# A change to a kernel

A Trainium2 kernel in raw Bass for eight cores. Each change is traced through the code before it is run; then its result is given, and at the end why.

## The inputs

From the reference program:

~~~python
D_MODEL = 1024
BATCH = 8
SEQ = 2048
DEPTH = 1
N_MEM = 256
EPS = 1e-6
MLA_HEADS = 8
MLA_NOPE = 64
MLA_ROPE = 32
MLA_V = 64
MLA_Q_RANK = 384
MLA_KV_RANK = 256
ROPE_THETA = 10000.0
Q_BLOCK = 128
GLA_HEADS = 4
GLA_DK = 64
GLA_DV = 128
GLA_GATE_RANK = 16
GLA_TAU = 16.0
GLA_CHUNK = 64
X_HEADS = 4
X_DH = 128
D_FF = 2816
N_BRANCH = 3
IN_WIDTHS = (MLA_Q_RANK, MLA_KV_RANK, MLA_ROPE,
             GLA_HEADS * GLA_DK, GLA_HEADS * GLA_DK, GLA_HEADS * GLA_DV, GLA_GATE_RANK, GLA_HEADS * GLA_DV,
             X_HEADS * X_DH,
             N_BRANCH * D_MODEL)
D_IN = (MLA_Q_RANK + MLA_KV_RANK + MLA_ROPE + 2 * GLA_HEADS * GLA_DK + 2 * GLA_HEADS * GLA_DV
        + GLA_GATE_RANK + X_HEADS * X_DH + N_BRANCH * D_MODEL)
kernel_name = "hybrid_mla_gla_xattn_macaron"
def setup_inputs(seed: int = 0) -> dict:
    key = jax.random.key(seed)
    ks = iter(jax.random.split(key, 40))
    L, D, F = DEPTH, D_MODEL, D_FF
    def w(shape, fan_in):
        return jax.random.normal(next(ks), shape, jnp.float32) * (fan_in ** -0.5)
    def gain(shape):
        return 1.0 + 0.05 * jax.random.normal(next(ks), shape, jnp.float32)
    def bias(shape, s=0.1):
        return s * jax.random.normal(next(ks), shape, jnp.float32)
    x = jax.random.normal(next(ks), (BATCH, SEQ, D), jnp.float32)
    mem = jax.random.normal(next(ks), (BATCH, N_MEM, D), jnp.float32)
    start = jax.random.randint(next(ks), (BATCH, 1), 0, 4096, dtype=jnp.int32)
    positions = (start + jnp.arange(SEQ, dtype=jnp.int32)[None, :]).astype(jnp.int32)
    return {
        "x": x, "mem": mem, "positions": positions,
        "ffn1_norm": gain((L, D)), "ffn1_wg": w((L, D, F), D), "ffn1_wu": w((L, D, F), D), "ffn1_wd": w((L, F, D), F),
        "mix_norm": gain((L, D)), "mem_norm": gain((L, D)),
        "w_in": w((L, D, D_IN), D), "gate_bias": bias((L, N_BRANCH, D)),
        "mla_q_norm": gain((L, MLA_Q_RANK)),
        "mla_w_uq": w((L, MLA_Q_RANK, MLA_HEADS * (MLA_NOPE + MLA_ROPE)), MLA_Q_RANK),
        "mla_kv_norm": gain((L, MLA_KV_RANK)),
        "mla_w_ukv": w((L, MLA_KV_RANK, MLA_HEADS * (MLA_NOPE + MLA_V)), MLA_KV_RANK),
        "mla_w_o": w((L, MLA_HEADS * MLA_V, D), MLA_HEADS * MLA_V),
        "gla_w_a2": w((L, GLA_GATE_RANK, GLA_HEADS * GLA_DK), GLA_GATE_RANK),
        "gla_b_a": bias((L, GLA_HEADS * GLA_DK)),
        "gla_o_norm": gain((L, GLA_DV)),
        "gla_w_o": w((L, GLA_HEADS * GLA_DV, D), GLA_HEADS * GLA_DV),
        "x_w_kv": w((L, D, 2 * X_HEADS * X_DH), D),
        "x_w_o": w((L, X_HEADS * X_DH, D), X_HEADS * X_DH),
        "w_out": w((L, D, D), D),
        "ffn2_norm": gain((L, D)), "ffn2_wg": w((L, D, F), D), "ffn2_wu": w((L, D, F), D), "ffn2_wd": w((L, F, D), F),
        "final_norm": gain((D,)),
    }
~~~

## The kernel

This version passes the check below. Parts that the changes do not touch are left out, as marked.

~~~python
import math
import numpy as np
import concourse.bass as bass
import concourse.mybir as mybir
from concourse.bass_utils import run_bass_kernel_spmd
F32 = mybir.dt.float32
BF16 = mybir.dt.bfloat16
I32 = mybir.dt.int32
AF = mybir.ActivationFunctionType
ALU = mybir.AluOpType
D = 1024
S = 2048
# ... lines 13 to 15 left out
TT = 512
NT = S // TT
ND = DFF // 128
# ... lines 19 to 29 left out
PARTS = ((0, 4), (4, 3), (7, 4), (11, 4), (15, 3), (18, 4))
WIDE = ((0, 6), (6, 6), (12, 6), (18, 4))
JOINT = {1: (0, 1, 2), 2: (2, 3)}
CLOSING = (0, 1, 2)
MZ_END = (3, 0, 1)
NRING = 7
def norm_steps(w, t):
    return [("sq", w, t, c) for c in range(8)] + [("on", w, t)] + [("nm", w, t, c) for c in range(8)]
def down_steps(f, s, t):
    return [("dn", f, s, c, t) for c in range(8)]
def joint(pace, f, side):
    for s in range(1, len(PARTS) - 1):
        base, ns = PARTS[s]
        for j in range(base, base + ns):
            for t in JOINT[f]:
                pace.put(("gu", f, j, t))
                for x in side[:1]:
                    pace.all(x)
                side = side[1:]
        for t in JOINT[f]:
            pace.all(down_steps(f, s, t))
    assert not side
def closing_runs(f, w, order):
    s = len(PARTS) - 1
    base, ns = PARTS[s]
    return ([("gu", f, j, t) for t in order for j in range(base, base + ns)], [x for t in order for x in down_steps(f, s, t)],
            [x for t in order for x in norm_steps(w, t)])
def wide_steps(f, t):
    o = []
    for s, (base, ns) in enumerate(WIDE):
        o += [("gx", f, j, t) for j in range(base, base + ns)]
# ... lines 61 to 82 stand in the diff
            + [("uk", t, j) for j in range(2)] + [("lo", t, "q")] + [("uk", t, j) for j in (2, 3)] + [("uv", t, i) for i in range(4)])
def query_steps(t, heads):
    return [("q", t, h) for h in heads]
def gates_steps(t):
    return ([("gv", t, 0), ("ga", t), ("gv", t, 1), ("gv", t, 2), ("ge", t), ("gv", t, 3)]
            + [("gq", t, p) for p in range(2)] + [("gk", t, p) for p in range(2)] + [("kt", t)])
def chunk_steps(t):
    o = [("cha", t, 0), ("chd", t, 0)]
    for i in range(4):
        o.append(("cho", t, i))
        if i < 3:
# ... lines 94 to 123 left out
def cost(step):
    k = step[0]
    if k in ("gu", "gw", "gx"):
        return 16
    if k in ("dn", "dx"):
        return (PARTS if k == "dn" else WIDE)[step[2]][1]
# ... lines 130 to 139 left out
    if k in ("on", "cha", "chd", "chn", "xs", "sc"):
# ... lines 141 to 144 left out
    if k == "dg":
        return (1, 1, 0.5)[step[3]]
    if k == "lo":
        return 1
    return 0
OPS = {"xa": "cS", "xr": "le", "xn": "L", "gu": "sL", "gw": "LsLL", "gx": "tLL", "dn": "L", "dx": "L", "sq": "cL", "on": "le", "nm": "L", "const": "L" * 14,
       "rope": "M" * 7, "rope1": "M" * 5, "rope2": "nS", "mq": "c", "mo": "le", "mn": "M" * 8, "mk": "c", "mv": "c",
       "tl": "MMMMMLLL", "q": "cL", "sc": "e", "nrm": "leL", "ga": "eellXX", "ge": "eeeeSS", "gq": "LL", "gk": "L", "kt": "L", "xq": "L",
       "cha": "L", "chd": "SSSS", "cho": "c", "chn": "leL", "xs": "e", "xv": "leL", "gr": "tLM", "out": "L", "dh": "Mc", "zr": "le",
       "zs": "M"}
# ... lines 155 to 162 stand in the diff
        return "cc" if by_act(step) else "LL"
    if k == "ls":
        return "ccL" if step[2] == "kv" else "ccLc"
    if k == "lo":
        return "leMM" if step[2] == "kv" else "leMMM"
    if k == "dg":
        return "eSS" if step[3] == 1 else "eS"
    if k == "mz":
        return "tL" if step[3] == 2 else "tLL"
    return OPS.get(k, "")
def needs(step):
    k, t, i = step[0], (*step, 0)[1], step[-1]
    if k == "pv":
        d = i - 4 * t
        return [("sc", *step[1:]) if d < 0 else ("dg", t, step[2], (0, 1, 2, 1)[d]), ("uv", t, 3)]
    if k in ("sc", "dg"):
        return [("q", t, step[2]), ("uk", t, step[2] // 2), ("tl", t), ("nm", "n", t - 1, 7) if t else ("nm", "u", CLOSING[-1], 7)]
    if k == "nrm":
        return [("pv", t, i, 4 * t + 2), ("q", t, 7)] + ([("mz", t - 1, *MZ_END)] if t else [("dn", 1, len(PARTS) - 1, 7, 2)])
# ... lines 182 to 188 stand in the diff
        return [("ls", t, i)]
    if k in ("uk", "uv"):
        return [("lo", t, "kv")]
    if k == "q":
        return [("lo", t, "q")]
    if k == "ga":
        return [("tl", t)]
    if k == "gu":
        if t == 2:
            return [("nm", "n", i, 7)] + ([("nm", "z", 1, 7)] if step[2] == 0 else [])
        return [("nm", "x", i, 7) if i >= 2 else ("xn", i, 7)]
    if k == "gx":
        before = {(1, 3): ("nm", "x", 3, 7), (2, 0): ("nm", "u", 3, 7), (2, 1): ("nm", "z", 0, 7)}[t, i]
# ... lines 202 to 208 stand in the diff
    if k == "kv":
        return [("nm", "u", t, 7)] + ([("out", t - 1, 7), ("nm", "n", t - 1, 3)] if t else []) + ([("gx", 2, ND - 1, 0)] if t == 3 else [])
    if k == "gv" and i == 0:
        return [("lo", t, "q")]
    if k == "xq":
        return [("kt", t)] + ([("xv", t, i - 2)] if i >= 2 else [])
    if k == "gq":
        return [("ge", t)]
    if k == "kt":
        return [("gk", t, 1)]
# ... lines 219 to 224 left out
    if k == "chn":
        return [("cho", t, i)] + ([("mz", t - 1, 3, 1, 1)] if t else [("dn", 1, len(PARTS) - 1, 7, 0)])
# ... lines 227 to 230 left out
    if k == "gr":
        return [("chn", t, 3), ("xv", t, 3), ("nm", "u", t, 7)]
    if k == "mz":
        return [[("nrm", t, 7), ("gr", t, 3)], [("gr", t, 3)], [("xv", t, 3), ("gr", t, 3)]][step[3]]
    if k == "out":
        return [("mz", t, 3, 0, 1)] + ([("dx", 1, len(WIDE) - 1, 7, 3)] if t == 3 else [])
    if k == "sq":
        w, t = step[1:3]
        full, wide = ("dn", len(PARTS) - 1), ("dx", len(WIDE) - 1)
        if w == "n":
            return [("out", t, i)]
        if w == "x":
            return []
        kind, last = wide if (w, t) in (("u", 3), ("z", 0), ("z", 1)) else full
        return [(kind, 1 if w == "u" else 2, last, i, t)]
# ... lines 246 to 251 stand in the diff
    if b[0] == "gu":
        return len(JOINT[b[1]])
    if b[0] == "dn":
        return 4 * len(JOINT[b[1]]) + (4 if b[1:3] == (2, len(PARTS) - 1) else 0)
    return USES[b[0]]
class Pace:
    def __init__(self):
        self.order, self.when = [], {}
        self.free = [0.0, 0.0, 0.0]
        self.table = {"ln"}
        self.squares = self.moved = 0.0
        self.turn = 0
# ... lines 264 to 266 left out
    def empty(self, b):
        return self.ready.get(self.held[b][1][0], NEVER) if b in self.held else 0.0
# ... lines 269 to 275 left out
            chosen[n] = b
            t = max(t, self.empty(b))
        return t, chosen
    def transfer(self, b, n, moved):
        if n < NRING:
            return moved, 0.0
        wide = from_f32(b)
        end = max(self.freed.get(self.loads[n - NRING], NEVER) if n - NRING < len(self.loads) else NEVER, moved) + (3.1 if wide else 1.6)
        return end, end + (2.8 if wide else 2.2)
    def begin(self, s):
# ... lines 286 to 291 stand in the diff
        n, moved = len(self.loads), self.moved
        for b in blocks(s):
            if b not in self.left:
                moved, landing = self.transfer(b, n, moved)
                t = max(t, landing)
                n += 1
        if cost(s) == 0:
            t = max(t, self.free[1 if operations(s).islower() or s[0] == "sq" else 2] - PATIENCE)
        return max(t, self.free[0])
    def rank(self, s, progress, main, i):
        seed = SEEDS[min(self.turn // SEGMENT, len(SEEDS) - 1)]
        a, b = ((seed * (self.turn * 31 + i * 7 + k) * 2654435761 >> 7) % 1024 / 1024 for k in (1, 2))
        wait = max(self.begin(s) - self.free[0], SLACK)
        return wait + WAIT_SHARE * a, progress + PROGRESS_SHARE * b * (seed > 0) - (LEAD if main else 0.0) - (0.0 if cost(s) else LIGHT), i
    def put(self, s):
# ... lines 307 to 325 left out
        for n, b in self.choose(s)[1].items():
            kind, end = tiles(s)[n]
            self.bank[s, n] = b, self.held.get(b, (None, None))[1]
# ... lines 329 to 338 left out
    def all(self, steps):
        for s in steps:
            self.put(s)
    def weave(self, *groups, until=None):
        runs = [(g, list(r)) for g, group in enumerate(groups) for r in group if r]
        total = [sum(max(cost(s), 0.1) for r in group for s in r) or 1.0 for group in groups]
        done, at = [0.0] * len(groups), [0] * len(runs)
        while True:
            left = [i for i, (_g, r) in enumerate(runs) if at[i] < len(r)]
            if not left or until is not None and not any(runs[i][0] == until for i in left):
                return [[x for i in left if runs[i][0] == g for x in runs[i][1][at[i]:]] for g in range(len(groups))]
            i = min(left, key=lambda i: self.rank(runs[i][1][at[i]], done[runs[i][0]] / total[runs[i][0]], runs[i][0] == until, i))
            g, r = runs[i]
            self.turn += 1
            self.put(r[at[i]])
            done[g] += max(cost(r[at[i]]), 0.1)
# ... lines 355 to 361 stand in the diff
PATIENCE = 5.0
LEAD = 0.2
LIGHT = 1.0
LIMITS = {"f": 8, "w": 4, "n": 2, "s": 3, "o": 2, "g": 2, "m": 8}
def mixer_steps(pace):
    low, gated, cross, att, merge, normed = [], [], [], [], [], []
    for t in range(NT):
        low += proj_steps(t) + query_steps(t, range(8))
        gated += gates_steps(t) + chunk_steps(t)
        cross += cross_steps(t)
        att += attention_steps(t)
        merge += merge_steps(t) + out_steps(t)
        normed += norm_steps("n", t)
# ... lines 375 to 380 stand in the diff
    low, gated, cross = ([x for x in r if x not in gone] for r in (low, gated, cross))
    pace.weave([n + att], [low, gated, cross], [merge[:-2], normed[:-17]], [fill, closed])
    pace.weave([merge[-2:], normed[-17:]], [[("gu", 2, j, 2) for j in range(4)]])
def ffn2_steps(pace):
    pace.weave([[("gu", 2, j, 3) for j in range(4)]], [[x for t in JOINT[2] for x in down_steps(2, 0, t)]])
    joint(pace, 2, [])
    g, d, n = closing_runs(2, "z", JOINT[2])
    pace.weave([g], [n[:9]], [d[:8]])
    o = [("zl",)]
    for h in range(2):
# ... lines 391 to 399 left out
    pace.all(o)
def plan():
    pace = Pace()
    ffn1_steps(pace)
    mixer_steps(pace)
    ffn2_steps(pace)
    return pace
def by_act(step):
    k, t = step[0], step[1]
    if k == "uk":
        return t == 0 or step[2] % 2 == 0
    if k in ("uv", "gv", "kv"):
        return t < 2 or (k == "gv" and step[2] % 2 == 0)
    return False
# ... lines 414 to 420 stand in the diff
        return {"act": ("l", "r")}
    if k == "xn":
        return {"dve": ("n",)}
    if k == "gw":
        return {"pe": ("g", "u"), "act": ("silu",), "dve": ("s", "m", "a")}
    if k == "gu":
        return {"pe": ("g", "u"), "act": ("silu",), "dve": ("a",)}
    if k == "gx":
        return {"pe": ("g", "u"), "act": ("tanh",), "dve": ("m", "a")}
    if k in ("dn", "dx"):
# ... lines 431 to 433 left out
    if k == "on":
        return {"pe": ("o",), "act": ("l", "r")}
    if k == "nm":
        return {"dve": ("o",)}
    if k == "const":
        return {"dve": tuple(f"c{i}" for i in range(20))}
    if k == "rope":
# ... lines 441 to 445 left out
    if k == "mq":
        return {"act": ("q",)}
    if k == "mo":
        return {"pe": ("o",), "act": ("l", "r")}
    if k == "mn":
        return {"dve": tuple(f"n{c}" for c in range(8))}
    if k in ("mk", "mv"):
# ... lines 453 to 473 left out
    if k == "ga":
        return {"pe": ("p0", "p1"), "act": ("x0", "x1", "l0", "l1"), "dve": ("s0", "s1")}
# ... lines 476 to 512 left out
def tiles(step):
    k = step[0]
    if k == "xo" and step[2] == 0:
        return {"n": ("n", (("xr", step[1]), "l"))}
    if k == "gu":
        return {"g": ("f", (step, "silu")), "u": ("f", (step, "a"))}
    if k == "gw":
        return {"g": ("f", (step, "s")), "u": ("f", (step, "m"))}
    if k == "gx":
        return {"g": ("w", (step, "m")), "u": ("w", (step, "a"))}
    if k in ("dn", "dx"):
        return {"y": ("f" if k == "dn" else "w", (step, "h"))}
    if k in ("on", "mo"):
        return {"o": ("n", (step, "l"))}
    if k in ("mk", "mv", "kv", "uv", "gv", "kt", "xq", "xs"):
# ... lines 528 to 540 left out
    if k == "ga":
        return {"p0": ("m", (step, "x0")), "p1": ("m", (step, "x1"))}
# ... lines 543 to 567 left out
def blocks(step):
    k = step[0]
    if k == "gu":
        return [("gu", step[1], step[2])]
    if k == "gw":
        return [("gu", 1, step[1])]
    if k == "dn":
        return [("dn", step[1], step[2], step[3] // 4)]
    if k == "gx":
        return [("gx", *step[1:])]
    if k == "dx":
        return [("dx", step[1], step[2], step[4], step[3] // 2)]
    if k == "dh":
        return [("dn", 2, len(PARTS) - 1, step[2] // 4)]
    if k == "mk":
        return [("xw", step[1] // 2)]
    if k == "mv":
# ... lines 585 to 606 left out
def from_f32(block):
    return block[0] in ("gu", "dn", "xw", "gx", "dx") or block[1] == 0
# ... lines 609 to 632 left out
GU = [_s for _s in ORDER if _s[0] in ("gu", "gw", "gx")]
# ... lines 634 to 640 left out
PART_OF = {j: (s, base, ns) for s, (base, ns) in enumerate(PARTS) for j in range(base, base + ns)}
class Lane:
# ... lines 643 to 645 left out
    def wait_ge(self, sem, count):
        if count > self.seen.get(sem.name, 0):
            self.seen[sem.name] = count
            self.engine.wait_ge(sem, count)
def build_program():
# ... lines 651 to 659 left out
    def semaphore(name):
        return enter(nc.semaphore(name))
    x_d = din("x", [NT, 128, 8 * TT])
    mem_d = din("memt", [4, 128, 512])
# ... lines 664 to 682 left out
    qh = sb("qh", [128, 8, TT], BF16)
    ring = [sb(f"ring{i}", [128, 2048], BF16) for i in range(NRING)]
    X = [sb(f"X{i}", [128, TT], F32) for i in range(9)]
    M = sb("M", [128, 4, TT], F32)
# ... lines 687 to 707 left out
    PE, ACT, DVE = done["pe"], done["act"], done["dve"]
# ... lines 709 to 713 left out
    mem_in = semaphore("mem_in")
    pos_in = [semaphore(f"pos_in{t}") for t in range(NT)]
    slot_in = {q: [semaphore(f"{q}_slot_in{i}") for i in range(NRING)] for q in ("pool", "sp")}
# ... lines 717 to 756 left out
    def res_at(t, c):
        if t in (1, 2):
            return M[:, c, :] if c < 4 else X[5][:] if c == 4 else P[:, c - 5, :]
        return h_at(2, t, c)
    def xr_at(t, c):
        return half(M[:, c // 2, :], c % 2) if t == 0 else qh[:, c, :]
# ... lines 763 to 767 left out
    def kvq_at(t, i):
        return M[:, i - 1, :] if i else qh[:, 0:2, :].rearrange("p a n -> p (a n)").bitcast(F32)
# ... lines 770 to 786 left out
    def k_at(pr):
        return half(M[:, 0, :], pr)
    def kt_at(i):
        return bf(M[:, 1, :])[:, i * 256:(i + 1) * 256]
    def v_at(i):
        return half(M[:, 2 + i // 2, :], i % 2)
# ... lines 793 to 811 left out
    def ps(step, name):
        return psum[:, BANK[step, name], :]
    def after(name, step):
        engine, count = AT[step, name]
        return done[engine], count
    def empty(step, name):
        return (done[EMPTY[step, name][0]], EMPTY[step, name][1]) if EMPTY[step, name] else (PE, 0)
    def landed(block):
        return slot_in["pool" if from_f32(block) else "sp"][PLACE[block] % NRING], 16 * NTH[block]
    def weights(block, n, k):
        return ring[PLACE[block] % NRING][:, 0:n].rearrange("p (a b) -> p a b", a=k)
    def normed(f, t, k):
        if f == 2:
            return after("o", ("nm", "n", t, k))
        return after("n", ("xn", t, k)) if t < 2 else after("o", ("nm", "x", t, k))
    def u_there(t, k):
        return after("o", ("nm", "u", t, k)) if t < 3 else (u3_in, 16)
    def down_weights(f, s, c):
        base, ns = PARTS[s]
        w = ring[PLACE["dn", f, s, c // 4] % NRING][:, 0:512 * ns].rearrange("p (q j n) -> p q j n", q=2, j=ns)
        return [w[:, (c // 2) % 2, j, (c % 2) * 128:(c % 2 + 1) * 128] for j in range(ns)]
    def wide_weights(f, part, t, c):
        base, ns = WIDE[part]
        w = ring[PLACE["dx", f, part, t, c // 2] % NRING][:, 0:256 * ns].rearrange("p (j n) -> p j n", j=ns)
        return [w[:, j, c % 2 * 128:(c % 2 + 1) * 128] for j in range(ns)]
    def tensor(pe, e):
# ... lines 838 to 842 left out
        for s in ORDER:
            k = s[0]
            if k == "xo":
# ... lines 846 to 849 left out
                pe.wait_ge(*after("q", ("xa", t, c)))
                e.matmul(ps(("xo", t, 0), "n"), lhsT=ones[:], rhs=half(P[:, c // 2 % 2, :], c % 2), start=c == 0,
                         stop=c == 7).then_inc(PE, 1)
            elif k in ("gw", "gu", "gx"):
                f, j, t = (1, *s[1:]) if k == "gw" else s[1:]
# ... lines 855 to 857 left out
                for o, name in ((0, "g"), (8, "u")):
                    pe.wait_ge(*empty(s, name))
                    for c in range(8):
                        if k == "gw":
                            pe.wait_ge(*after("x", ("xa", t, c)))
                            source = xr_at(t, c)
                        else:
                            pe.wait_ge(*normed(f, t, c))
                            source = xn_at(t, c) if f == 1 else n2_at(t, c)
                        i = e.matmul(ps(s, name), lhsT=w[:, o + c, :], rhs=source, start=c == 0, stop=c == 7)
                    i.then_inc(PE, 1)
            elif k == "dn":
                f, part, c, t = s[1:]
                base, ns = PARTS[part]
                pe.wait_ge(*landed(("dn", f, part, c // 4)))
# ... lines 873 to 880 stand in the diff
                f, part, c, t = s[1:]
                base, ns = WIDE[part]
                pe.wait_ge(*landed(blocks(s)[0]))
                pe.wait_ge(*empty(s, "y"))
                w = wide_weights(f, part, t, c)
                for j in range(ns):
                    pe.wait_ge(*after("a", ("gx", f, base + j, t)))
                    i = e.matmul(ps(s, "y"), lhsT=w[j], rhs=a_at(f, t, j), start=j == 0, stop=j == ns - 1)
                i.then_inc(PE, 1)
            elif k == "on":
# ... lines 891 to 893 left out
            elif k == "mo":
                pe.wait_ge(*empty(s, "o"))
                for n in range(8):
                    pe.wait_ge(*after("q", ("mq", n // 2)))
# ... lines 898 to 900 left out
            elif k == "mk":
# ... lines 902 to 905 left out
                pe.wait_ge(*after("n7", ("mn",)))
                project(ps(s, "p")[:, 0:NMEM], w, h % 2 * 128, mt_at, 8).then_inc(PE, 1)
            elif k == "mv":
# ... lines 909 to 1076 left out
            elif k == "dh":
                h, c = s[1:]
                part = len(PARTS) - 1
                base, ns = PARTS[part]
                w = down_weights(2, part, c)
                pe.wait_ge(*landed(("dn", 2, part, c // 4)))
                pe.wait_ge(*empty(s, "y"))
                for j in range(ns):
                    pe.wait_ge(*after("a", ("gu", 2, base + j, 3)))
                    i = e.matmul(ps(s, "y")[:, h * 256:h * 256 + 256], lhsT=w[j], rhs=a_at(2, 3, j)[:, h * 256:h * 256 + 256], start=j == 0, stop=j == ns - 1)
# ... lines 1087 to 1095 left out
    def scalar(act, e):
        def inverse_root(s, out, source):
            e.activation(out=out, in_=source, func=AF.Ln, bias=eps_c).then_inc(ACT, 1)
            act.wait_ge(*after("l", s))
            e.activation(out=out, in_=out, func=AF.Exp, scale=-0.5).then_inc(ACT, 1)
        def silu_free(s):
# ... lines 1102 to 1104 left out
            if s in NORM_BEFORE:
                act.wait_ge(*after("o", ("nm", *NORM_BEFORE[s], 7)))
        act.wait_ge(setup, 1)
        e.activation(out=hv[:, 27:28], in_=eps_c, func=AF.Ln)
        for s in ORDER:
            k = s[0]
            if "act" in finishes(s):
                act.wait_ge(ACT, BEFORE[s]["act"] - 2)
            if k == "xa":
                t, c = s[1:]
                act.wait_ge(x_in[t][c // 2], 16)
                if t or c >= 4:
                    act.wait_ge(*after("o", ("xo", t, c - 4) if c >= 4 else ("xo", t - 1, c + 4)))
# ... lines 1118 to 1124 stand in the diff
            elif k == "gu":
                act.wait_ge(*after("g", s))
                silu_free(s)
                e.activation(out=silu_at(s), in_=ps(s, "g"), func=AF.Silu).then_inc(ACT, 1)
            elif k == "gx":
                act.wait_ge(*after("g", s))
                silu_free(s)
                e.activation(out=silu_at(s), in_=ps(s, "g"), func=AF.Tanh, scale=0.5).then_inc(ACT, 1)
            elif k == "sq":
                w, t, c = s[1:]
# ... lines 1135 to 1140 stand in the diff
                else:
                    act.wait_ge(*landed_sum(w, t, c))
                if c >= 2:
                    act.wait_ge(*after("s", ("sq", w, t, max(c - 2, 1))))
                elif (w, t) in SQ_BEFORE:
                    act.wait_ge(*after("o", ("nm", *SQ_BEFORE[w, t], 7)))
                if w == "n":
                    act.wait_ge(*after("s", ("mz", t, *MZ_END)))
                if (w, t) in FILL_NORMS:
                    act.wait_ge(*after("a", GU_BEFORE[w, t]))
                e.activation(out=turns[c % 2], in_=source, func=AF.Square, scale=D ** -0.5).then_inc(ACT, 1)
            elif k == "on":
                act.wait_ge(*after("o", s))
                inverse_root(s, norm_places(*s[1:])[2], ps(s, "o"))
            elif k == "rope2":
                act.wait_ge(*after("a11", ("rope1", s[1])))
                e.activation(out=table(s[1], 0, 64), in_=X[5][table_rows(s[1]):table_rows(s[1]) + 64, :], func=AF.Sin).then_inc(ACT, 1)
# ... lines 1158 to 1164 stand in the diff
                e.activation(out=X[8][:, 0:256], in_=ps(s, "o")[:, 0:256], func=AF.Ln, bias=eps_c).then_inc(ACT, 1)
                act.wait_ge(*after("l", s))
                e.activation(out=X[8][:, 0:256], in_=X[8][:, 0:256], func=AF.Exp, scale=-0.5).then_inc(ACT, 1)
            elif k == "mk":
                act.wait_ge(*after("p", s))
                e.activation(out=kxT[:, s[1], :], in_=ps(s, "p")[:, 0:NMEM], func=AF.Copy).then_inc(ACT, 1)
            elif k == "mv":
                act.wait_ge(*after("p", s))
                e.activation(out=vx[:, s[2], s[1] * 256:(s[1] + 1) * 256], in_=ps(s, "p")[:, 0:256], func=AF.Copy).then_inc(ACT, 1)
            elif k == "kv" and by_act(s):
                act.wait_ge(*after("p", s))
                act.wait_ge(*kvq_free(s[1], s[2]))
                if s[1] >= 2 and s[2]:
                    act.wait_ge(*after("o", ("nm", "n", s[1] - 1, s[2] - 1)))
                    act.wait_ge(res_out[s[2] - 1], 16 * (s[1] - 1))
                e.activation(out=kvq_at(s[1], s[2]), in_=ps(s, "p"), func=AF.Copy).then_inc(ACT, 1)
            elif k == "ls":
                t, w = s[1:]
                names = {"kv": (3, 4), "q": (0, 1, 2)}[w]
                for i, name in zip(names, "abc"):
# ... lines 1185 to 1190 left out
                    elif t:
                        act.wait_ge(*after("p", ("chn", t - 1, 3)))
                        if t >= 2:
                            act.wait_ge(*after("o", ("nm", "n", t - 1, 4)))
# ... lines 1195 to 1197 left out
            elif k == "lo":
# ... lines 1199 to 1204 left out
                else:
                    act.wait_ge(*after("n7", ("mn",)))
                inverse_root(s, X[4][:], ps(s, "o"))
# ... lines 1208 to 1214 left out
            elif k == "uv" and by_act(s):
                t, i = s[1:]
                act.wait_ge(*after("p", s))
                if t:
                    act.wait_ge(spilled[2], 64)
                    act.wait_ge(*after("o", ("nm", "u", 2, 7)))
# ... lines 1221 to 1224 left out
            elif k in ("sc", "dg"):
# ... lines 1226 to 1229 left out
                else:
                    act.wait_ge(*after("o", ("nm", "u", CLOSING[-1], 7)))
                if t >= 2:
                    act.wait_ge(*after("o", ("nm", "n", t - 1, 7)))
# ... lines 1234 to 1278 left out
            elif k == "chn":
# ... lines 1280 to 1285 left out
                inverse_root(s, X[6][:], ps(s, "p"))
# ... lines 1287 to 1323 left out
            elif k == "zr":
                h = s[1]
                act.wait_ge(*after("o", ("zo", h, 7)))
                inverse_root(s, X[4 + h][:, 0:256], ps(("zo", h, 0), "n")[:, 0:256])
    def vector(dve, e):
# ... lines 1329 to 1340 left out
        e.memset(ones[:], 1.0)
        e.memset(one_c, 1.0)
        for i in range(2):
            e.memset(gU[i][:], 0.0)
            e.memset(gS[0][i][:], 0.0)
        e.memset(va[:, 0:4, :, 1, :], 1.0)
        e.memset(eps_c, EPS).then_inc(setup, 1)
        for s in ORDER:
            k = s[0]
            if "dve" in finishes(s):
                dve.wait_ge(DVE, BEFORE[s]["dve"] - 2)
            if k == "xa":
                t, c = s[1:]
                dve.wait_ge(x_in[t][c // 2], 16)
                dve.wait_ge(vecs_in, 16)
                ts(xr_at(t, c), h_at(1, t, c), vcol(V_F1 + c), None, ALU.mult).then_inc(DVE, 1)
            elif k == "xn":
                t, c = s[1:]
                dve.wait_ge(*after("r", ("xr", t)))
                scaled(xn_at(t, c), h_at(1, t, c), V_F1 + c, X[4 + t][:]).then_inc(DVE, 1)
            elif k == "gw":
                j, t = s[1:]
                th, r = silu_at(s), X[4 + t][:]
                if TURN[s] >= 2:
                    dve.wait_ge(*after("a", GU[TURN[s] - 2]))
                dve.wait_ge(*after("g", s))
                dve.wait_ge(*after("r", ("xr", t)))
# ... lines 1368 to 1373 left out
            elif k == "gu":
# ... lines 1375 to 1378 left out
            elif k == "gx":
# ... lines 1380 to 1385 left out
            elif k == "dn":
                f, part, c, t = s[1:]
                h = h_at(f, t, c)
                dve.wait_ge(*after("y", s))
                if part:
                    dve.wait_ge(*after("h", ("dn", f, part - 1, c, t)))
# ... lines 1392 to 1394 left out
            elif k == "dx":
                f, part, c, t = s[1:]
                h = h_at(f, t, c)
                dve.wait_ge(*after("y", s))
                if part:
                    dve.wait_ge(*after("h", ("dx", f, part - 1, c, t)))
# ... lines 1401 to 1405 left out
            elif k == "sq":
                w, t, c = s[1:]
                turns, total, _ = norm_places(w, t)
                if c == 0:
                    continue
                dve.wait_ge(*after("a", s))
                if c == 1:
                    tt(total, turns[0], turns[1], ALU.add).then_inc(DVE, 1)
                    continue
                dve.wait_ge(*after("s", ("sq", w, t, c - 1)))
# ... lines 1416 to 1422 stand in the diff
                    dve.wait_ge(*after("p", ("mz", t, *MZ_END)))
                scaled(norm_to(w, t, c), norm_from(w, t, c), norm_gain[w] + c, norm_places(w, t)[2]).then_inc(DVE, 1)
            elif k == "const":
                n = 0
                def step(i):
                    nonlocal n
                    i.then_inc(DVE, 1)
                    dve.wait_ge(*after(f"c{n}", s))
# ... lines 1431 to 1437 stand in the diff
                        step(tt(w32, w32, part, ALU.subtract))
                    if i:
                        step(stt(wa2[:], part, vcol(V_SEL + i), wa2[:], ALU.mult, ALU.add))
                    else:
                        step(ts(wa2[:], part, vcol(V_SEL), None, ALU.mult))
                step(ts(hv[:, 0:24], vecs[:, V_GB:V_GB + 24], 0.5, None, ALU.mult))
                step(ts(hv[:, 24:25], vcol(V_ON), 0.5, None, ALU.mult))
                step(ts(hv[:, 25:27], vecs[:, V_BA:V_BA + 2], -1.0, None, ALU.mult))
                for i in range(2):
                    for o in range(2):
# ... lines 1448 to 1450 left out
            elif k in ("rope", "rope1"):
# ... lines 1452 to 1462 left out
                if k == "rope1":
# ... lines 1464 to 1468 left out
                    continue
# ... lines 1470 to 1483 left out
            elif k == "mn":
                dve.wait_ge(*after("r", ("mo",)))
                for c in range(8):
                    scaled(mt_at(c), M[:, c // 2, (c % 2) * 256:(c % 2 + 1) * 256], V_MEM + c, X[8][:, 0:256]).then_inc(DVE, 1)
            elif k == "kv" and not by_act(s):
                dve.wait_ge(*after("p", s))
                dve.wait_ge(*kvq_free(s[1], s[2]))
                if s[1] >= 2 and s[2]:
                    dve.wait_ge(*after("o", ("nm", "n", s[1] - 1, s[2] - 1)))
# ... lines 1493 to 1547 left out
            elif k == "nrm":
# ... lines 1549 to 1553 left out
                else:
                    dve.wait_ge(*after("y", ("dn", 1, len(PARTS) - 1, 7, 2)))
# ... lines 1556 to 1581 left out
            elif k == "kt":
                dve.wait_ge(*after("p", s))
                copy(bf(M[:, 1, :]), bf(ps(s, "p"))).then_inc(DVE, 1)
# ... lines 1585 to 1600 left out
            elif k == "chn":
# ... lines 1602 to 1605 left out
                else:
                    dve.wait_ge(*after("y", ("dn", 1, len(PARTS) - 1, 7, 0)))
# ... lines 1608 to 1613 left out
            elif k == "xv":
# ... lines 1615 to 1619 left out
                else:
                    dve.wait_ge(*after("y", ("dn", 1, len(PARTS) - 1, 7, 1)))
# ... lines 1622 to 1646 left out
            elif k == "out":
# ... lines 1648 to 1651 left out
                elif t == 0:
                    dve.wait_ge(*after("h", ("dn", 1, len(PARTS) - 1, c, 0)))
                else:
                    dve.wait_ge(*after("h", ("dx", 1, len(WIDE) - 1, c, 3)))
                stt(res_at(t, c), ps(s, "p"), 0.5, res_at(t, c), ALU.mult, ALU.add).then_inc(DVE, 1)
            elif k == "dh":
                h, c = s[1:]
                part = len(PARTS) - 1
                dst = h_at(2, 3, c)[:, h * 256:h * 256 + 256]
                dve.wait_ge(*after("y", s))
                dve.wait_ge(*after("h", ("dn", 2, part - 1, c, 3)))
# ... lines 1663 to 1668 left out
    def ring_load(lane, e, block, out, source):
# ... lines 1670 to 1673 left out
        e.dma_start(out=out, in_=source).then_inc(slot_in["pool" if from_f32(block) else "sp"][n % NRING], 16)
    def sync(sp, e):
# ... lines 1676 to 1683 left out
        e.dma_start(out=vecs[:], in_=vecs_d).then_inc(vecs_in, 16)
        sp.wait_ge(*landed(LOADS[0]))
        for i in range(4):
            x_load(1, i)
        sp.wait_ge(*landed(LOADS[2]))
        for i in range(4):
            x_load(2, i)
        for s in ORDER:
            for block in LOAD_AFTER.get(s, ()):
                if not from_f32(block):
# ... lines 1694 to 1707 stand in the diff
            if s[:3] == ("nm", "x", 3) and s[3] < 4:
                sp.wait_ge(*after("o", s))
                x3_load(s[3] + 12)
            for t in range(NT):
                if s == (("const",), ("const",), ("rope2", 0), ("rope2", 1))[t]:
                    sp.wait_ge(*after("c19", s) if t < 2 else after("sin", s))
                    e.dma_start(out=X[4].bitcast(I32)[table_rows(t):table_rows(t) + 64, :],
                                in_=pos_d[:, t * TT:(t + 1) * TT]).then_inc(pos_in[t], 16)
            if s == ("nm", "u", 1, 7):
                sp.wait_ge(*after("o", s))
                sp.wait_ge(spilled[1], 64)
                for i in range(4):
                    x_load(3, i)
            if s[:2] == ("nm", "z") and s[3] % 2:
                t, c = s[2], s[3] - 1
                sp.wait_ge(*after("o", s))
                e.dma_start(out=out_d[t][:, c * TT:(c + 2) * TT].rearrange("p (c n) -> p c n", c=2),
                            in_=h_pair(2, t, c)).then_inc(stored, 16)
            if s[0] == "zs" and s[2] % 4 == 3:
                h, c = s[1], s[2] - 3
                sp.wait_ge(*after("o", s))
                e.dma_start(out=out_d[3].rearrange("p (c n) -> p c n", c=8)[:, c:c + 4, h * 256:(h + 1) * 256],
                            in_=hS[:, 1, c:c + 4, h * 256:(h + 1) * 256]).then_inc(stored, 16)
        sp.wait_ge(stored, 16 * 16)
    def gpsimd(pool, e):
        def f32_load(block):
            slot = ring[PLACE[block] % NRING]
            if block[0] in ("gu", "gx"):
# ... lines 1736 to 1741 left out
            elif block[0] == "dx":
                f, part, _t, q = block[1:]
                base, ns = WIDE[part]
                ring_load(pool, e, block, slot[:, 0:256 * ns], dn_d[f][q, :, base * 256:(base + ns) * 256])
            else:
                f, part, half_ = block[1:]
                base, ns = PARTS[part]
                ring_load(pool, e, block, slot[:, 0:512 * ns].rearrange("p (q n) -> p q n", q=2),
                          dn_d[f][2 * half_:2 * half_ + 2, :, base * 256:(base + ns) * 256].rearrange("q p n -> p q n"))
        todo = list(range(NMB))
        def convert():
            for b in todo[:1]:
                cols = next(c for (i, c) in MB.values() if i == b)
                e.dma_start(out=wb_d[b][:, 0:cols], in_=wm_d[b][:, 0:cols]).then_inc(converted, 16)
            del todo[:1]
# ... lines 1757 to 1763 stand in the diff
                e.dma_start(out=utri[:], in_=utri_d).then_inc(small_in, 16)
                e.dma_start(out=ident[:], in_=ident_d).then_inc(small_in, 16)
                e.dma_start(out=smask[:], in_=smask_d).then_inc(small_in, 16)
            f32_load(block)
            if n >= 9:
                convert()
            if n >= 14 and n % 2:
                convert()
        def krope(t):
            pool.wait_ge(*after("kr", ("tl", t)))
# ... lines 1774 to 1782 left out
        for s in ORDER:
            for block in LOAD_AFTER.get(s, ()):
                if from_f32(block) and block not in first:
                    f32_load(block)
                    if block[0] in ("gx", "dx"):
                        convert()
            if s[:3] == ("dn", 1, len(PARTS) - 1) and s[3] % 2 and s[4]:
# ... lines 1790 to 1793 left out
            if s == ("gr", 0, 0):
                pool.wait_ge(spilled[2], 64)
                pool.wait_ge(*after("o", ("nm", "u", 2, 7)))
# ... lines 1797 to 1815 left out
            if s == later(("gx", 2, ND - 1, 0), ("nm", "u", 3, 7)):
                pool.wait_ge(*after("u", ("gx", 2, ND - 1, 0)))
                pool.wait_ge(*after("o", ("nm", "u", 3, 7)))
                e.dma_start(out=nt[:, 0], in_=B[:, :, 3 * TT:4 * TT]).then_inc(u3_in, 16)
            for t in (1, 2):
                if s == later(("nm", "z", t - 1, 7), ("sq", "n", t, 7)):
# ... lines 1822 to 1829 left out
    def squares_free(t):
        return after("o", ("on", "n", t - 1)) if t else after("o", ("nm", "x", 3, 7))
    def landed_sum(w, t, c):
# ... lines 1833 to 1835 left out
        return after("h", ("dx", f, len(WIDE) - 1, c, t) if (w, t) in FILL_NORMS else ("dn", f, len(PARTS) - 1, c, t))
# ... lines 1837 to 1845 left out
    return nc
TWO_PI = 2.0 * math.pi
C1 = 6.28125
C2 = TWO_PI - C1
MZ = {t: [s for s in ORDER if s[0] == "mz" and s[1] == t] for t in range(NT)}
FILL_NORMS = (("u", 3), ("z", 0), ("z", 1))
AT_POSITION = {s: i for i, s in enumerate(ORDER)}
GU_BEFORE = {x: max((g for g in GU if AT_POSITION[g] < AT_POSITION["sq", *x, 0]), key=AT_POSITION.get) for x in FILL_NORMS}
NORM_BEFORE = {}
for _g in GU:
# ... lines 1856 to 1862 stand in the diff
LOAD_AFTER = {}
_last = {}
for _s in ORDER:
    for _b in blocks(_s):
        _last[_b] = _s
for _i, _b in enumerate(LOADS):
    if _i >= NRING:
        LOAD_AFTER.setdefault(_last[LOADS[_i - NRING]], []).append(_b)
def _prep_shared(inp):
    f32 = np.float32
# ... lines 1873 to 1904 left out
    def ffn_w(a, b, c):
        wg, wu, wd = g(a)[0], g(b)[0], g(c)[0]
        gu = np.empty((ND, 128, 2048), f32)
        for i in range(ND):
            sl = slice(i * 128, (i + 1) * 128)
            gu[i, :, 0:1024], gu[i, :, 1024:2048] = tiled(wg[:, sl]), tiled(wu[:, sl])
        dn = np.stack([tiled(wd[:, q * 256:(q + 1) * 256]) for q in range(4)])
        return gu, dn
# ... lines 1913 to 1975 left out
~~~

## The check

Each version is built for the chip and then run in the instruction-level simulator with its race detector on. The run must end, and the outputs must be finite and agree with the reference within bounds. A version can fail by a data race, a semaphore race, a deadlock, NaN or inf, wrong values, a read of memory that it has not written, or a refusal by the build. The simulator fills memory that was never written with NaN and refuses most reads of bytes that still belong to an earlier tile.

## Change 1, to the kernel above

~~~diff
--- before.py
+++ after.py
@@ -61,22 +61,29 @@
         o += [("dx", f, s, c, t) for c in range(8)]
     return o
 def ffn1_steps(pace):
-    x1 = []
+    ns = PARTS[0][1]
     for c in range(8):
         pace.all([("xa", 0, c), ("xo", 0, c)])
-        x1 += [("xa", 1, c), ("xo", 1, c)]
-    pace.all([("xr", 0), ("gw", 0, 0), ("gw", 1, 0)] + [("xn", 0, c) for c in range(8)] + [("gw", 2, 0)])
-    pace.all(x1 + [("xr", 1), ("gw", 0, 1), ("gw", 1, 1)] + [("xn", 1, c) for c in range(8)] + [("gw", 2, 1)])
-    down = [x for t in JOINT[1] for x in down_steps(1, 0, t)]
-    pace.weave([[("gu", 1, 3, 0), ("gu", 1, 3, 1)] + [("gu", 1, j, 2) for j in range(4)]], [norm_steps("x", 2)], [down])
+    pace.all([("xr", 0)] + [("gw", j, 0) for j in range(3)])
+    for c in range(8):
+        pace.all([("xa", 1, c), ("xo", 1, c)])
+    pace.all([("xr", 1), ("gw", 3, 0)])
+    x2 = [[("xa", 2, c), ("xo", 2, c)] for c in range(8)]
+    n, d = [[("xn", t, c) for c in range(8)] for t in range(2)], [down_steps(1, 0, t) for t in range(2)]
+    for x in [[("gw", 0, 1), ("gw", 1, 1)], *x2[0:4], [("gw", 2, 1)], *x2[4:8], [("xr", 2), ("gw", 3, 1)], n[0][0:4],
+              [("nm", "x", 2, c) for c in range(8)], d[0][0:4], [("gu", 1, 0, 2)]]:
+        pace.all(x)
+    pace.weave([[("gu", 1, j, 2) for j in range(1, ns)]], [n[0][4:8] + d[0][4:8] + n[1] + d[1]])
+    pace.all(down_steps(1, 0, 2))
     joint(pace, 1, side_steps())
 def side_steps():
     x3 = norm_steps("x", 3)
     rope = [[[("rope", t)], [("rope1", t)], [("rope2", t)]] for t in range(NT)]
-    o = [[("const",)], [], x3[0:2], x3[2:4], [], [], x3[4:6], x3[6:8], x3[8:9], *rope[0], x3[9:11], x3[11:13], *rope[1], x3[13:15], x3[15:17]]
-    o += [[("mq", i)] for i in range(4)] + [[("mo",)], [], [("mn",)], []]
-    o += [[("mk", h)] for h in range(4)] + [[("mv", a, b)] for a in range(2) for b in range(2)]
-    return o + rope[2] + rope[3]
+    o = [[("const",)], [], *rope[0], *rope[1]]
+    o += [[("mq", i), ("mq", i + 1)] for i in (0, 2)] + [[("mo",)], [], [("mn",)], []]
+    o += [[("mk", h), ("mk", h + 1)] for h in (0, 2)] + [[("mv", a, b) for b in range(2)] for a in range(2)]
+    o += [x for c in range(8) for x in ([x3[c]], [])[:1 + c % 2]]
+    return o + [[x3[8]], x3[9:11], x3[11:13], x3[13:15], x3[15:17]] + rope[2] + rope[3]
 def proj_steps(t):
     return ([("kv", t, 3), ("kv", t, 4), ("ls", t, "kv"), ("tl", t), ("kv", t, 0), ("kv", t, 1), ("lo", t, "kv"), ("kv", t, 2),
              ("ls", t, "q")]
@@ -155,8 +162,12 @@
 LENGTH = {"S": 0.25, "M": 0.45, "L": 0.69, "X": 1.3}
 TABLES = {"e": {"exp", "ln"}, "l": {"ln"}, "t": {"exp", "silu"}, "s": {"silu"}, "n": {"silu"}}
 COLUMN, ACT_OP, TABLE_LOAD = 0.2155, 0.62, 1.3
+def root_step(w, t):
+    return ("xr", t) if (w, t) == ("x", 2) else ("on", w, t)
 def operations(step):
     k = step[0]
+    if k == "xa":
+        return "cS" if step[1] < 2 else "c"
     if k in ("kv", "uv", "gv"):
         return "c" if by_act(step) else "L"
     if k == "uk":
@@ -182,7 +193,7 @@
     if k == "on":
         return [("sq", *step[1:], 7)]
     if k == "nm":
-        return [("on", *step[1:3])]
+        return [root_step(*step[1:3])]
     if k == "ls":
         return [("kv", t, 4)] + ([("nm", "n", t - 1, 3)] if t else []) if i == "kv" else [("kv", t, 2)] + ([("nm", "n", t - 1, 4)] if t else [])
     if k == "lo":
@@ -202,7 +213,8 @@
         return [("nm", "x" if t == 1 else "n", i, 7), before]
     if k in ("dn", "dx"):
         base, ns = (PARTS if k == "dn" else WIDE)[step[2]]
-        return [("gu" if k == "dn" else "gx", t, base + ns - 1, i)] + ({("dx", 1, 3): [("nm", "u", 1, 7)], ("dx", 2, 1): [("nm", "z", 0, 7), ("nm", "n", 1, 7)],
+        s0 = k == "dn" and t == 1 and step[2] == 0 and i < 2
+        return [("gw", 3, i) if s0 else ("gu" if k == "dn" else "gx", t, base + ns - 1, i)] + ({("dx", 1, 3): [("nm", "u", 1, 7)], ("dx", 2, 1): [("nm", "z", 0, 7), ("nm", "n", 1, 7)],
                                                                                                  ("dn", 2, 2): [("nm", "z", 1, 7)]}.get((k, t, i), []))
     if k == "ge":
         return [("ga", t), ("lo", t, "q")]
@@ -246,6 +258,7 @@
     return []
 DELAY = {("dx", 1, 0, 0, 3): (("nm", "u", 1, 7), 12.0), ("dx", 2, 0, 0, 1): (("nm", "z", 0, 7), 14.0),
          ("dn", 2, 0, 0, 2): (("nm", "z", 1, 7), 14.0), ("kv", 3, 3): (("gx", 2, ND - 1, 0), 6.0)}
+ARRIVAL = {("xa", 0): 8.0, ("gw", 0, 0): 13.0, ("xa", 1): 25.0, ("xa", 2): 40.0}
 NEVER = 1e9
 USES = {"xw": 2, "cq": 2, "ukv": 8, "uq": 4, "gv": 4, "gq": 2, "gk": 2, "xq": 2, "gr": 2, "gz": 2, "wo": 2, "wout": 2, "gx": 1, "dx": 2}
 def uses(b):
@@ -286,6 +299,7 @@
         t = self.choose(s)[0]
         for n in needs(s):
             t = max(t, self.ready.get(n, NEVER))
+        t = max(t, ARRIVAL.get(s[:3], 0.0))
         if s in DELAY:
             n, after = DELAY[s]
             t = max(t, self.ready.get(n, NEVER) + after)
@@ -355,7 +369,7 @@
             at[i] += 1
 SLACK = 0.1
 SEGMENT = 40
-SEEDS = (725, 812, 0, 433, 157, 950, 727, 214, 0, 649, 881, 961, 568, 0,
+SEEDS = (0, 812, 0, 433, 157, 950, 727, 214, 0, 649, 881, 961, 568, 0,
           0, 0, 0, 0, 231, 0, 0, 0, 0, 0, 0, 0, 0, 0, 0, 0, 0, 283, 163, 446, 527, 0, 794, 659, 0)
 WAIT_SHARE = 0.6
 PROGRESS_SHARE = 0.1
@@ -375,6 +389,7 @@
     fill = wide_steps(1, 3) + wide_steps(2, 0) + wide_steps(2, 1)
     closed = norm_steps("u", 3) + norm_steps("z", 0) + norm_steps("z", 1)
     g, d, n = closing_runs(1, "u", CLOSING)
+    pace.turn = 47
     first = [r[:m] for r, m in ((low, 28), (gated, 11), (cross, 8))]
     _, n, _, own = pace.weave([g], [n], [d], first, until=2)
     gone = set(pace.order)
@@ -414,7 +429,7 @@
 def finishes(step):
     k = step[0]
     if k == "xa":
-        return {"act": ("q",), "dve": ("x",)}
+        return {"act": ("q",), "dve": ("x",)} if step[1] < 2 else {"act": ("q",)}
     if k == "xo":
         return {"pe": ("o",)}
     if k == "xr":
@@ -873,8 +888,7 @@
                 pe.wait_ge(*empty(s, "y"))
                 w = down_weights(f, part, c)
                 for j in range(ns):
-                    pe.wait_ge(*after("a", ("gw" if f == 1 and t < 2 and base + j < 3 else "gu",
-                                            *(() if f == 1 and t < 2 and base + j < 3 else (f,)), base + j, t)))
+                    pe.wait_ge(*after("a", ("gw", j, t) if f == 1 and t < 2 and not part else ("gu", f, base + j, t)))
                     i = e.matmul(ps(s, "y"), lhsT=w[j], rhs=a_at(f, t, j), start=j == 0, stop=j == ns - 1)
                 i.then_inc(PE, 1)
             elif k == "dx":
@@ -1118,7 +1132,7 @@
                 e.activation(out=half(P[:, c // 2 % 2, :], c % 2), in_=h_at(1, t, c), func=AF.Square, scale=D ** -0.5).then_inc(ACT, 1)
             elif k == "xr":
                 act.wait_ge(*after("o", ("xo", s[1], 7)))
-                inverse_root(s, X[4 + s[1]][:], ps(("xo", s[1], 0), "n"))
+                inverse_root(s, X[(4, 5, 8)[s[1]]][:], ps(("xo", s[1], 0), "n"))
             elif k == "gw":
                 act.wait_ge(*after("s", s))
                 e.activation(out=silu_at(s), in_=silu_at(s), func=AF.Silu).then_inc(ACT, 1)
@@ -1135,6 +1149,7 @@
                 turns = norm_places(w, t)[0]
                 source = norm_from(w, t, c)
                 if (w, t) == ("x", 3):
+                    act.wait_ge(*after("n7", ("mn",)))
                     act.wait_ge(xs_in[c % 4], 16 * (1 + c // 4))
                 elif w == "x":
                     act.wait_ge(x_in[t][c // 2], 16)
@@ -1158,7 +1173,7 @@
             elif k == "mq":
                 i = s[1]
                 act.wait_ge(mem_in, 64)
-                act.wait_ge(*after("o", ("nm", "x", 3, 7)))
+                act.wait_ge(*after("o", ("nm", "x", 2, 7)))
                 e.activation(out=half(X[6 + i // 2][:], i % 2), in_=M[:, i, :], func=AF.Square, scale=D ** -0.5).then_inc(ACT, 1)
             elif k == "mo":
                 act.wait_ge(*after("o", s))
@@ -1416,7 +1431,7 @@
                 tt(whole_sum(w, t) if c == 7 else total, total, turns[c % 2], ALU.add).then_inc(DVE, 1)
             elif k == "nm":
                 w, t, c = s[1:]
-                dve.wait_ge(*after("r", ("on", w, t)))
+                dve.wait_ge(*after("r", root_step(w, t)))
                 if (w, t) == ("x", 3):
                     dve.wait_ge(xs_in[c % 4], 16 * (3 + c // 4))
                 if w == "n":
@@ -1431,7 +1446,7 @@
                     n += 1
                 w32, part = X[4][:, 0:256], half(X[5][:], 0)[:, 0:256]
                 dve.wait_ge(wa2_in, 16)
-                dve.wait_ge(*after("a", ("gw", 2, 1)))
+                dve.wait_ge(*after("a", ("gw", 3, 1)))
                 for i in range(3):
                     step(copy(part, w32))
                     if i < 2:
@@ -1694,14 +1709,16 @@
                     sp.wait_ge(converted, 16 * NMB)
                     b, n = MB[block[0], block[2]]
                     ring_load(sp, e, block, ring[PLACE[block] % NRING][:, 0:n], wb_d[b][:, 0:n])
-            if s == ("gw", 2, 1):
-                sp.wait_ge(*after("a", s))
+            if s == ("xn", 1, 7):
+                sp.wait_ge(*after("n", ("xn", 0, 7)))
+                sp.wait_ge(*after("a", ("gw", 3, 1)))
                 e.dma_start(out=X[4][:, 0:256], in_=wa2_d).then_inc(wa2_in, 16)
+            if s == ("const",):
+                for i in range(4):
+                    e.dma_start(out=M[:, i, :], in_=mem_d[i]).then_inc(mem_in, 16)
+            if s == ("mo",):
                 for c in range(4):
                     x3_load(c)
-            if s == ("on", "x", 3):
-                for i in range(4):
-                    e.dma_start(out=M[:, i, :], in_=mem_d[i]).then_inc(mem_in, 16)
             if s[:3] == ("sq", "x", 3):
                 sp.wait_ge(*after("a", s))
                 x3_load(s[3] + 4)
@@ -1757,7 +1774,7 @@
         pool.wait_ge(x_in[0][1], 16)
         first = [b for b in LOADS if b[0] == "xw" or b[:2] in (("gu", 1), ("dn", 1))]
         for n, block in enumerate(first):
-            if n == 3:
+            if n == 4:
                 pool.wait_ge(x_in[1][2], 16)
             if n == 6:
                 pool.wait_ge(x_in[2][3], 16)
@@ -1856,7 +1873,7 @@
     _n = [x for x in FILL_NORMS if AT_POSITION["nm", *x, 7] < AT_POSITION[_g]]
     if _n:
         NORM_BEFORE[_g] = max(_n, key=lambda x: AT_POSITION["nm", *x, 7])
-SQ_BEFORE = {("x", 3): ("x", 2)} | {("u", a): ("u", b) for a, b in zip(CLOSING[1:], CLOSING)}
+SQ_BEFORE = {("u", a): ("u", b) for a, b in zip(CLOSING[1:], CLOSING)}
 WIDE_OF = {j: base for base, ns in WIDE for j in range(base, base + ns)}
 def later(a, b):
     return max(a, b, key=AT_POSITION.get)
~~~

### Trace

1. Hunks in order.
 - ffn1_steps/side_steps: the order changes. t=0 and t=1 run four `gw` each, tile 2 gains `("xa", 2, c)`, `("xo", 2, c)` and `("xr", 2)`, and x3 moves behind mq, mo, mn, mk and mv.
 - `root_step`: the root of x,2 comes from `("xr", 2)`. `operations("xa")` drops the vector part for t=2.
 - `needs`: `nm` and `dn` name the new steps.
 - `ARRIVAL`, `begin`, `SEEDS`, `pace.turn`: planning numbers.
 - `finishes("xa")`: for t=2 only `{"act": ("q",)}`.
 - PE `dn`: waits on `gw` for all of part 0.
 - ACT `xr`: root goes to X[4], X[5] or X[8].
 - ACT `sq` x,3 waits on n7 of mn; `mq` waits on nm x,2,7.
 - DVE `nm` waits on `root_step`; `const` waits on gw(3,1).
 - SP: the wa2 load moves to xn(1,7), mem into M to const, x3 loads to mo.
 - Pool: threshold 3 becomes 4. `SQ_BEFORE` loses x,3.

2. PE `dn`, part 0: PARTS[0] = (0, 4), so j runs 0 to 3 and for t in 0, 1 the wait is `("gw", j, t)`. Both lists hold gw 0 to 3 for t=0 and t=1, and t=2 uses `gu`. For later parts `base + j` with `gu` is right. Every name exists; this closes.

3. wa2 into X[4]: does a reader of the t=0 root remain? X[4] is read by `gw(j, 0)` and `xn(0, c)` on DVE. SP waits on n of xn(0,7) and a of gw(3,1), which follows gw(3,0) on DVE. Taken at the planned counts, this closes it.

4. Mem into M at const: `xr_at(0, c)` is in M, read by PE in `gw(j, 0)`. SP has already waited on a of gw(3,1) at xn(1,7). That product needs PE to have finished gw(3,1), and the Trainium skill's TensorE page states that matmuls start and complete in program order, so gw(3,0) is through with M. At planned counts this closes. The place of the x3 slots is in lines left out, so the load at mo cannot be tested in full.

5. `mq` writes X[6] and X[7] after nm x,2,7. `mo` writes X[8] later on ACT, so the x,2 root is no longer needed by then. x,3 squares wait on n7 of mn, which follows mo's matmuls and mn's reads of X[8]. Nothing suspect shows in the printed lines.

6. The new `("xa", 2, c)` steps, engine by engine.
 ACT: `if k == "xa"` waits x_in[2][c // 2] and xo four steps earlier, then squares into a half of P and increments ACT once. `finishes` gives act ("q",), which agrees.
 PE: `xo` waits on q of `("xa", t, c)`. This agrees too.
 DVE: the diff has no hunk in this branch, and its lines stand printed:
 `if k == "xa":` ... `dve.wait_ge(x_in[t][c // 2], 16)` ... `ts(xr_at(t, c), h_at(1, t, c), vcol(V_F1 + c), None, ALU.mult).then_inc(DVE, 1)`.
 The test is on k alone. Only the leading `if "dve" in finishes(s):` is conditional, and it covers just the pipeline wait. So does the vector loop still execute a write for t=2? ORDER holds `("xa", 2, c)` for c 0 to 7, so it does, eight times.

7. Where does that write land? `xr_at(t, c)` returns `half(M[:, c // 2, :], c % 2) if t == 0 else qh[:, c, :]`. For t=2 it is qh[:, c, :], the same 1024 bytes per partition that hold the scaled x of tile 1. The order is gw(0,1), gw(1,1), xa/xo(2,0..3), gw(2,1), xa/xo(2,4..7), xr(2), gw(3,1).
 PE at gw(2,1) reads `source = xr_at(1, c)`, qh[:, 0] to qh[:, 7], and so does gw(3,1).
 First trip: DVE reaches xa(2,0) after its gw(1,1) work, waits only on x_in[2][0] and vecs_in, both DMA semaphores, and overwrites qh[:, 0].
 Last trip: xa(2,7) overwrites qh[:, 7] ahead of DVE's gw(3,1) work.

8. Does anything order PE against these writes? PE's wait per c in `gw` is `after("x", ("xa", 1, c))`, a DVE count reached before tile 1's first gw. PE's other waits are on empty PSUM banks, released by earlier steps, and on landed weights. PE does wait on q of xa(2,c) in `xo`, but that is an ACT increment; ACT and DVE do xa separately, and no printed ACT wait covers the DVE half. In the other direction DVE's xa(2,c) waits on nothing from PE beyond gw(1,1), whereas gw(2,1) reads qh afterwards. The write of qh[:, 0] and the matmul read of qh[:, 0] in gw(2,1) are therefore unordered both ways. The Trainium skill's architecture page says that engines run in parallel and that unsynchronised access to the same memory is a real hazard.

9. Semaphore counts: the eight `then_inc(DVE, 1)` are absent from `finishes`, so on the printed definitions AT and BEFORE do not count them. From xa(2,0) onward the DVE semaphore runs ahead of the plan, by 4 after x2[0:4] and by 8 after x2[4:8]. A wait for a of gw(3,1) taken alone is met up to eight increments early, and so is the one for n of xn(0,7), so the order credited in step 3 fails as well: the wa2 load can begin too soon. Counts that run ahead release waits, so this does not itself hang.

10. Values: gw(2,1) and gw(3,1) would multiply tile 2's x by weights intended for tile 1, wrong but finite. That appears only at the comparison of outputs, after the unordered access has been seen. Nothing in the printed change is illegal for the build: qh is in range for c 0 to 7 and the operand types are those of t=1.

11. Weighing. The unordered pair DVE write / PE read on qh is present on every schedule and comes early, in ffn1. The shifted DVE counts add more unordered pairs afterwards, and wrong values would be last. The forecast is a data race, with qh written by DVE in xa(2,c) against the PE reads of gw(2,1).

Verdict before the run: it fails with a data race (chance of passing: 4 in 100).

### Result

The version failed with a data race.

~~~text
RaceCondition: Single-core race (core 0)
READ(qh) without proper synchronization with prior op WRITE(qh) which is DVE instruction #43, but this READ is only synchronized with DVE instructions through #40.
Prior Instruction I-12902 : DVE TensorScalarPtr out=[dt.bfloat16@qh_set:[[4096, 128], [1, 512]]] in=[dt.float32@va_set+2048:[[6144, 128], [1, 512]], dt.float32@vecs_s_set:[[78, 128], [1, 1]]] op0=AluOpType.mult reverse0=False op1=AluOpType.bypass reverse1=False apply_transpose=False is_tensor_scalar_addr=False is_scalar_tensor_tensor=False is_tensor_tensor_scan=False negate_second_output=False  update:S[dve_done]++1
Current Instruction I-202 :  PE Matmult out=[dt.float32@ps_all_set+3584:[[4096, 128], [1, 512]]] in=[dt.bfloat16@qh_set:[[4096, 128], [1, 512]], dt.bfloat16@ring2_set:[[2048, 128], [1, 128]]] start_tensor_calc=True stop_tensor_calc=False tile_size=(128, 128) tile_position=(0, 0) 
~~~

## Why change 1 failed

Another version passed the same check. Against the failing version:

~~~diff
--- before.py
+++ after.py
@@ -1366,6 +1366,8 @@
                 dve.wait_ge(DVE, BEFORE[s]["dve"] - 2)
             if k == "xa":
                 t, c = s[1:]
+                if t == 2:
+                    continue
                 dve.wait_ge(x_in[t][c // 2], 16)
                 dve.wait_ge(vecs_in, 16)
                 ts(xr_at(t, c), h_at(1, t, c), vcol(V_F1 + c), None, ALU.mult).then_inc(DVE, 1)
~~~

The change adds `("xa", 2, c)` to ORDER and makes `finishes` return only `{"act": ("q",)}` for it, but the vector branch still tests just `if k == "xa":`. For t=2 it therefore runs `ts(xr_at(t, c), ...).then_inc(DVE, 1)` eight times, although the plan behind AT counts none of them. `xr_at(2, c)` falls to `qh[:, c, :]`, the place of tile 1's scaled x.

The message names I-12902, a vector multiply that writes the first 512 elements of qh, as DVE instruction #43, and a PE matmul that reads the same bytes while synchronized with DVE only through #40. The writer is xa(2,0): xa(1,0) writes the same bytes, but PE waits for it by name, and the repair takes away only xa(2,c). The reader is likely gw(2,1) with c = 0: the matmul starts an accumulation with qh as an input, and no wait of that step covers an uncounted write. The message prints no step names.

The repair's `if t == 2:` and `continue` skip both the write and the increment, so DVE's counts agree with `finishes` again. That cures the cause.

The fault would hold on a chip too: the Trainium skill's architecture overview says engines run in parallel and unsynchronised access to the same memory is a real hazard. gw(2,1) and gw(3,1) could multiply tile 2's values, and every later DVE wait could pass up to eight increments early (not run).

The trace in hindsight. The forecast was right, by the right cause. Step 6 decided it: the vector branch tests k alone, so `("xa", 2, c)` still writes, and step 7 placed the write in qh.

Step 8's conclusion holds for qh[:, 0], and the message agrees: the read is synchronized through #40 and the write is #43. Its "waits on nothing from PE beyond gw(1,1)" is too wide: it holds for c 0 to 3, but before xa(2,4..7) DVE's gw(2,1) has waited on g and on u of gw(2,1), so those four writes race with gw(3,1). Part of PE's waits in `gw` stand in lines left out.

Step 10 is false in "weights intended for tile 1": `blocks` gives `("gu", 1, step[1])` for `gw`, with no tile in it, so every tile uses the same weights; the fault in value would be tile 2's x in products kept as tile 1's. Its forecast of finite wrong values rests on no run. Steps 3 and 4 closed on planned counts; step 9 rightly reopened step 3.

The result settles the doubt whether the write executes. The passing version lacks the shifted counts too, since `continue` skips the `then_inc`.

To carry over. When a step kind is reused for a new tile and its `finishes` entry drops an engine, check that this engine's emit branch is skipped for that tile too, and where its index helpers send the write.
